# A change to a kernel

A Trainium2 kernel in raw Bass. Each change is traced through the code before it is run; then its result is given, and at the end why.

## The inputs

From the reference program:

~~~python
D_MODEL = 1024
BATCH = 1
SEQ = 1024
DEPTH = 2
GRID_W = 64
HEAD_DIM = 64
N_BRANCH = 4
BRANCH_W = 256
Q_BLOCK = 128
ROPE_THETA = 10000.0
EPS = 1e-6
NEG_INF = -1e30
MLA_HEADS = 4
MLA_Q_LORA = 256
MLA_KV_LORA = 128
MLA_NOPE = 64
MLA_ROPE = 32
MLA_V = 64
GQA_HEADS = 4
GQA_KV_HEADS = 2
DIL_PATTERNS = ((128, 1), (512, 4), (2048, 16))
DIL_GROUPS = 3
DIL_HEADS = 4
WIN_HEADS = 4
WIN_KV_HEADS = 2
WIN_HALF = 128
WIN_BLOCK = 128
T5_BUCKETS = 32
T5_MAX_DIST = 1024
T5_HEADS = DIL_GROUPS * DIL_HEADS + WIN_HEADS
IN_WIDTHS = (
    MLA_Q_LORA, MLA_KV_LORA, MLA_ROPE,
    GQA_HEADS * HEAD_DIM, GQA_KV_HEADS * HEAD_DIM, GQA_KV_HEADS * HEAD_DIM,
    DIL_GROUPS * DIL_HEADS * HEAD_DIM, DIL_GROUPS * DIL_HEADS * HEAD_DIM, DIL_GROUPS * DIL_HEADS * HEAD_DIM,
    WIN_HEADS * HEAD_DIM, WIN_KV_HEADS * HEAD_DIM, WIN_KV_HEADS * HEAD_DIM,
    N_BRANCH * BRANCH_W,
    N_BRANCH * D_MODEL,
)
IN_WIDTH = sum(IN_WIDTHS)
_drawn_inputs = setup_inputs
def setup_inputs(seed: int = 0) -> dict:
    key = jax.random.key(seed)
    ks = jax.random.split(key, 16)
    f32 = jnp.float32
    def nrm(k, shape, scale):
        return jax.random.normal(k, shape, f32) * scale
    def gain(k, shape):
        return 1.0 + 0.05 * jax.random.normal(k, shape, f32)
    return {
        "x": nrm(ks[0], (BATCH, SEQ, D_MODEL), 1.0),
        "norm_g": gain(ks[1], (DEPTH, D_MODEL)),
        "w_in": nrm(ks[2], (DEPTH, D_MODEL, IN_WIDTH), D_MODEL ** -0.5),
        "mla_q_norm_g": gain(ks[3], (DEPTH, MLA_Q_LORA)),
        "mla_kv_norm_g": gain(ks[4], (DEPTH, MLA_KV_LORA)),
        "w_mla_q_up": nrm(ks[5], (DEPTH, MLA_Q_LORA, MLA_HEADS * (MLA_NOPE + MLA_ROPE)), MLA_Q_LORA ** -0.5),
        "w_mla_kv_up": nrm(ks[6], (DEPTH, MLA_KV_LORA, MLA_HEADS * (MLA_NOPE + MLA_V)), MLA_KV_LORA ** -0.5),
        "gqa_q_norm_g": gain(ks[7], (DEPTH, HEAD_DIM)),
        "gqa_k_norm_g": gain(ks[8], (DEPTH, HEAD_DIM)),
        "win_sink": nrm(ks[9], (DEPTH, WIN_HEADS), 0.5),
        "t5_table": nrm(ks[10], (T5_BUCKETS, T5_HEADS), 0.2),
        "w_branch": nrm(ks[11], (DEPTH, N_BRANCH, BRANCH_W, D_MODEL), BRANCH_W ** -0.5),
        "w_out": nrm(ks[12], (DEPTH, D_MODEL, D_MODEL), D_MODEL ** -0.5),
        "final_norm_g": gain(ks[13], (D_MODEL,)),
    }
def setup_inputs(seed=0):
    import zlib
    import numpy as np
    out = dict(_drawn_inputs(seed))
    spreads = {}
    factors = {'norm_g': 6.371,
     'mla_q_norm_g': 8.0,
     'mla_kv_norm_g': 8.0,
     'gqa_q_norm_g': 8.0,
     'gqa_k_norm_g': 8.0,
     'win_sink': 8.0,
     't5_table': 4.069}
    for name, (base, spread) in spreads.items():
        noise = np.random.default_rng([zlib.crc32(name.encode()), seed]).standard_normal(out[name].shape)
        drawn = base * np.exp(spread * noise) if base else spread * noise
        out[name] = jnp.asarray(drawn.astype(out[name].dtype))
    for name, factor in factors.items():
        out[name] = (out[name] * factor).astype(out[name].dtype)
    return out
~~~

## The kernel

This version passes the check below. Parts that the changes do not touch are left out, as marked.

~~~python
from contextlib import ExitStack
import numpy as np
import concourse.bass as bass
from concourse import mybir
F32 = mybir.dt.float32
F32R = mybir.dt.float32r
ALU = mybir.AluOpType
ACT = mybir.ActivationFunctionType
AX = mybir.AxisListType
P = 128
S = 1024
D = 1024
# ... lines 13 to 17 left out
BW = 256
BC = BW // P
HD = 64
HEADS = 4
# ... lines 22 to 27 left out
B_OFF = A_W
C_OFF = B_OFF + 512
C_W = 768
D_OFF = C_OFF + 3 * C_W
GATE_OFF = D_OFF + 512
MERGE_OFF = GATE_OFF + NB * BW
# ... lines 34 to 54 left out
def shape_constants():
# ... lines 56 to 58 left out
    for kind, ((half, dilation), stride) in enumerate(zip(PATTERNS + ((WIN, 1),), STRIDES + (1,))):
        onehot[t5_bucket(off * stride), kind, np.arange(TOEP)] = 1.0
        seen = (off * stride % dilation == 0) & (np.abs(off * stride) <= half * dilation)
        mask[kind] = np.where(seen, 0.0, MASKED)
# ... lines 63 to 93 left out
def build(nc, x, norm_g, w_in, q_norm_g, kv_norm_g, w_q_up, w_kv_up, gqa_q_g, gqa_k_g, win_sink,
          t5_table, w_branch, w_out, final_g, c_onehot, c_mask, c_rope_a, c_rope_b, c_ident,
          out):
    with ExitStack() as ctx:
# ... lines 98 to 105 left out
        xres = nc.dram_tensor("xres", [S, D], F32, kind="Internal").ap()
        toep = nc.dram_tensor("toep", [T5_HEADS, P * TOEP], F32, kind="Internal").ap()
        dil_out = nc.dram_tensor("dil_out", [GROUPS, S, BC * 2 * REC], F32, kind="Internal").ap()
# ... lines 109 to 129 left out
        bv = rows_buf[:, 2 * BW:2 * BW + S].rearrange("p (t c) -> p t c", t=ST)
# ... lines 131 to 150 left out
        b_last = rows_buf[:, 2 * BW:2 * BW + 6 * HD]
        yn = rows_buf[:, 0:2 * BW].rearrange("p (b c) -> p b c", b=2)
# ... lines 153 to 210 left out
        ps = ctx.enter_context(nc.psum_tensor("ps", [P, 8, HALF], F32))
# ... lines 212 to 247 left out
        fill_ready = sem("fill_ready")
        fill_freed = sem("fill_freed")
# ... lines 250 to 253 left out
        t_freed_act = sem("t_freed_act")
# ... lines 255 to 260 left out
        stack_rest = sem("stack_rest")
# ... lines 262 to 276 left out
        yh_set = sem("yh_set")
# ... lines 278 to 289 left out
        layer_sems = raw_in + x_in + dil_stored + bias_in + [
            gates_done, gates_ahead, v_rest, pt_high, pair_ready, pair_emptied, w_hi, w_split, params_in,
            upw_in, x_sq, var_set, rstd_set, xn_set, xt_ready, xg_set, xh_set, xl_set, tok_used, tok_ready,
            tok_freed, fill_ready, fill_freed, silu_set, silu_done, t_ready, t_freed_dve, t_freed_act,
# ... lines 294 to 305 left out
        tiles = []
        def tile(parts, branch=None, source="in", kk=None):
            tiles.append((source, parts, branch, kk))
            return len(tiles) - 1
        tgroups = []
        t_counts = {"dve": 0, "act": 0}
        def tgroup(who):
            t_counts[who] += 1
            tgroups.append((who, t_counts[who]))
            return len(tgroups) - 1
        def wait_tbank(eng, g):
            if g >= 2:
                who, n = tgroups[g - 2]
                eng.wait_ge(t_freed_dve if who == "dve" else t_freed_act, n)
        units = []
        o_counts = {"dve": 0, "act": 0}
        def unit(q, k, bias, chunks, who, **more):
            s = len(units)
            w = 2 if bias is None else 1
            ring, size = (2, S) if bias is None else (4, HALF if "sink" in more else 2 * P)
# ... lines 326 to 331 left out
            if bias is None:
# ... lines 333 to 340 left out
        branches = []
        for n in range(NB):
# ... lines 343 to 345 left out
            def gate_tiles(n):
                return [tile([(GATE_OFF + n * BW + c * P, P, 0)]) for c in range(BC)]
            if n < 2:
                b["gate_tiles"] = gate_tiles(n)
            b["passes"] = []
            def merge_tiles(n):
                return [tile([(MERGE_OFF + n * D + c * P, P, 0)], branch=(n, c)) for c in range(KC)]
            if n == 0:
                t = []
                u0 = len(units)
                for st, h, e in ((a, b, c) for a in range(0, ST, 2) for b in range(HEADS) for c in range(2)):
                    unit(aqT[0:QA, h, (st + e) * P:(st + e + 1) * P], akT[0:QA, h, :], None,
                         plain_chunks(lambda j: va[:, j, h, :]), "dve", st=st + e, head=h)
                b["passes"].append(dict(tiles=t, units=(u0, len(units))))
            elif n == 1:
                t = []
                u0 = len(units)
                for st in range(ST):
                    for h in range(HEADS):
                        kv = h // 2
                        unit(bq_stack[:, h, st * P:(st + 1) * P], bk_stack[:, kv, 0, :], None,
                             plain_chunks(lambda j: vb[j][:, kv, :]), "dve", st=st, head=h,
                             k_rest=bk_stack[:, kv, 1, :])
                b["passes"].append(dict(tiles=t, units=(u0, len(units))))
            elif n == 2:
                for g, r in enumerate(STRIDES):
# ... lines 372 to 378 stand in the diff
                        else:
                            nq = L // P
                            windows = [(c, P * j - 64, P) for c in range(r) for j in range(1, nq)]
                            windows += [(c, 0, 64) for c in range(r)] + [(c, L - 64, 64) for c in range(r)]
                        place = {w[:2]: i for i, w in enumerate(windows)}
                        for i in range(8):
                            for e in range(2):
                                cols = slice(e * HD, (e + 1) * HD)
                                if L == P:
                                    k0, nk, b0 = i * P, P, 0
                                    chunks = [(P, 0, cv[hp][:, i, cols])]
                                else:
                                    c, j = divmod(i, L // P)
                                    lo, hi = max(0, j * P - 64), min(L, j * P + 192)
                                    k0, nk, b0 = c * L + lo, hi - lo, lo - (j * P - 64)
                                    chunks, at = [], lo
                                    while at < hi:
                                        m = 64 if at == 0 or at == L - 64 else P
                                        chunks.append((m, at - lo, cv[hp][0:m, place[(c, at)], cols]))
                                        at += m
                                at = min(k0, S - 2 * P)
                                unit(cq_stack[hp][:, e, i * P:(i + 1) * P], ck_stack[hp][e][:, 0, at:at + 2 * P],
                                     table_g[:, hp * 2 + e, b0:b0 + nk], chunks, "act",
                                     st=i, head=hp * 2 + e, e=e, g=g, hp=hp, seen=(k0 - at, nk),
                                     k_rest=ck_stack[hp][e][:, 1, at:at + 2 * P])
                        b["passes"].append(dict(tiles=t, units=(u0, len(units)), g=g, hp=hp, windows=windows))
            else:
# ... lines 406 to 419 left out
                b["passes"].append(dict(tiles=t, units=(u0, len(units)), windows=[(0, P * j, P) for j in range(ST)]))
# ... lines 421 to 423 left out
                b["gate_tiles"] = gate_tiles(n)
            if n == 3:
                branches[2]["merge_tiles"] = merge_tiles(2)
            if n != 2:
                b["merge_tiles"] = merge_tiles(n)
            b["span"] = b["passes"][0]["units"][0], b["passes"][-1]["units"][1]
            branches.append(b)
        branches[1]["tok_tiles"] = next_tok
        out_tiles = [tile([(c * HALF, HALF, 0)], source="out", kk=kk) for c in range(2) for kk in range(4)]
        def lags(u0):
            return (1, 2, 3) if units[u0]["ring"] == 2 else (2, 3, 4)
        PART = 10
        AHEAD = 4
        A_BANKS = [(st + 4) % ST for st in range(ST)]
        GATE_PART = 7
        PREP_PART = 9
# ... lines 440 to 446 stand in the diff
                part = [i for i in range(len(w)) if w[i][2] == rows]
                for i in range(0, len(part), 4):
                    p["v_groups"].append([None, part[i:i + 4], rows])
        def plan_units(u0, u1, y_by_tile, passes=()):
            y = []
            lt, lv, ly = lags(u0)
            for s in range(u0, u1 + ly):
                if u0 <= s - lt < u1:
                    u = units[s - lt]
                    for i in range(0, len(u["chunks"]), 4):
# ... lines 457 to 464 stand in the diff
        def dense_steps(b):
            u0, u1 = b["span"]
            tiles_at_once = 2 if b["n"] == 0 else 1
            for s in range(u0, u1 + 5):
                i = s - u0
                transposed = s - 1 if u0 <= s - 1 < u1 else None
                product = s - 2 if i >= 3 and i % 2 and s - 2 < u1 else None
                folded = s - 3 if i >= 4 and i % 2 == 0 and s - 3 < u1 else None
                tiles = tiles_at_once if i >= 8 and (i - 4) % (4 * tiles_at_once) == 0 else 0
                last = (i - 4) // 4
                yield s, s < u1, transposed, product, folded, range(last - tiles, last)
        def plan_dense(b):
            y = []
            for _, _, transposed, _, _, tiles in dense_steps(b):
                y += [tgroup("dve") for _ in tiles]
                if transposed is not None:
                    u = units[transposed]
                    u["groups"] = [(tgroup("dve"), u["chunks"][i:i + 4]) for i in range(0, ST, 4)]
            return y
        for b in branches:
            n = b["n"]
            if n == 0:
                b["prep"] = {}
                for s in range(ST + 3):
                    if s < ST:
                        b["prep"]["cq", s] = tgroup("dve")
                    if 0 <= s - 3:
                        b["prep"]["q", s - 3] = tgroup("act")
                        b["prep"]["k", s - 3] = tgroup("act")
            for p in b["passes"]:
# ... lines 495 to 502 stand in the diff
            if n == 0:
                prep_next = [(tgroup("dve"), tgroup("dve")) for _ in range(ST)]
        branches[1]["prep"] = prep_next
        def act_groups_before(g):
            return max([n for who, n in tgroups[:g] if who == "act"], default=0)
        fill_bank, fill_freed_at = [], []
        tile_used_at = {}
        merges = toks = silus = copies = rests = 0
        fill_kind, fill_copy = [], []
        for b in branches:
            n = b["n"]
            steps = b["passes"] + [b] if n >= 2 else [b] + b["passes"]
            start = len(fill_bank)
            for p in steps:
                tt = b["gate_tiles"] if p is b else p["tiles"]
                p["gate_fill" if p is b else "fill"] = len(fill_bank)
                for j, t in enumerate(tt):
                    for _ in range(2):
                        i = len(fill_bank) - start
                        if n == 3:
# ... lines 523 to 529 stand in the diff
                            fill_freed_at.append((silu_done, silus))
                        elif kind == "v":
                            copies += 1
                            fill_freed_at.append((fill_freed, copies))
                        else:
                            rests += 1
                            fill_freed_at.append((stack_rest, rests))
                        fill_copy.append((copies, rests, sum(x == "k" for x in fill_kind)))
                    tile_used_at[t] = fill_ready, len(fill_bank)
                if p is not b:
                    p["fill_end"] = len(fill_bank)
        for b in branches:
            for t in b["merge_tiles"]:
                merges += 2
                tile_used_at[t] = mg_ready, merges
        for i, group in enumerate((branches[0]["tok_tiles"], branches[1]["tok_tiles"], out_tiles[:4], out_tiles[4:])):
# ... lines 546 to 552 left out
        def stack_at(p, kind, j, e):
            if "g" in p:
                if kind == "q":
                    return cq_stack[p["hp"]][:, e, :], cq_stack[p["hp"]][:, e, :]
                return ck_stack[p["hp"]][e][:, 0, :], ck_stack[p["hp"]][e][:, 1, :]
            if kind == "q":
# ... lines 559 to 567 left out
        DIL_PER_SLOT = len(branches[2]["passes"]) * 8 // 4
        c_u0 = branches[2]["passes"][0]["units"][0]
        c_u1 = branches[2]["passes"][-1]["units"][1]
        pg_unit = [s for s, u in enumerate(units) if u["bias"] is not None for _ in u["groups"]]
        def loads_by(t):
            return sum(len(tiles[j][1]) + (tiles[j][2] is not None) for j in range(t % 2, t + 1, 2))
# ... lines 574 to 577 left out
        def _(sp):
# ... lines 579 to 591 left out
            with sp.Fori(0, DEPTH) as l:
# ... lines 593 to 603 left out
                def load_tile(t):
                    source, parts, branch, kk = tiles[t]
# ... lines 606 to 608 left out
                    for c0, w, at in parts:
                        if kk is not None:
# ... lines 611 to 615 left out
                    if branch is not None:
# ... lines 617 to 620 left out
                for t in branches[0]["tok_tiles"][:2]:
# ... lines 622 to 633 left out
                for t in branches[0]["tok_tiles"][2:]:
# ... lines 635 to 640 left out
                for b in branches[:2]:
                    for t in b["gate_tiles"] + (branches[1]["tok_tiles"] if b["n"] == 0 else []) + b["merge_tiles"]:
                        load_tile(t)
                dilated, windowed = branches[2:]
                dil_passes = dilated["passes"]
# ... lines 646 to 648 left out
                for i, p in enumerate(dil_passes):
# ... lines 650 to 652 left out
                    for t in p["tiles"]:
                        load_tile(t)
                windowed_tiles = windowed["passes"][0]["tiles"] + windowed["gate_tiles"]
# ... lines 656 to 682 left out
        def _(pe):
            pe.wait_ge(consts_in, 16 * 3)
            for h in range(T5_HEADS):
                kind = h // HEADS
# ... lines 687 to 690 left out
                picks = onehot_r[:, kind * TOEP:(kind + 1) * TOEP]
# ... lines 692 to 694 left out
            with pe.Fori(0, DEPTH) as l:
# ... lines 696 to 715 left out
                def wait_fill(f):
                    if fill_bank[f] in fill_bank[:f]:
                        before = f - 1 - fill_bank[:f][::-1].index(fill_bank[f])
                        pe.wait_ge(*fill_freed_at[before])
                def fill(f, t, half):
# ... lines 721 to 725 left out
                    toks = slice(half * HALF, (half + 1) * HALF)
                    w = (wh, wh, wl)[form][:, t % 2, k, :]
                    ah, al = act or (xh, xl)
                    x_part = (ah, al, ah)[form][:, k - ks[0], toks]
                    return pe.matmul(dst, w, x_part, start=m == 0, stop=m == 3 * len(ks) - 1)
                def fills_part(f0, tt, m0, m1):
                    for m in range(m0, min(m1, 2 * len(tt) * FILL_MMS)):
                        j, i = divmod(m, FILL_MMS)
                        t, f = tt[j // 2], f0 + j
                        if i == 0:
                            pe.wait_ge(w_split, t + 1)
                            wait_fill(f)
                        ins = one_product(ps[:, fill_bank[f], :], t, j % 2, i)
                        if i == FILL_MMS - 1:
                            inc(ins, fill_ready)
# ... lines 741 to 747 stand in the diff
                                           window_tokens(p["windows"][wi], STRIDES[p["g"]] if "g" in p else 1),
# ... lines 749 to 756 stand in the diff
                        h, i = divmod(m, mms)
                        t = branches[2]["merge_tiles"][h // 2]
                        count = 4 * KC + h
                        if i == 0:
                            pe.wait_ge(w_split, t + 1)
                            if h:
                                pe.wait_ge(sig_set, count)
                        if i == FILL_MMS and h:
                            pe.wait_ge(mg_done, count)
                        if i < FILL_MMS:
                            one_product(ps[:, 2, :], t, h % 2, i)
                        else:
                            ins = one_product(ps[:, 3, :], t, h % 2, i - FILL_MMS, range(KC, WSLOT), (yh, yl))
                            if i == mms - 1:
                                inc(ins, mg_ready)
# ... lines 772 to 792 left out
                tok_a = branches[0]["tok_tiles"]
# ... lines 794 to 808 left out
                def logits(s):
                    u = units[s]
                    for c in range(0, u["k"].shape[1], HALF):
# ... lines 812 to 814 left out
                        ins = pe.matmul(dst, u["q"], u["k"][:, c:c + w], start=True, stop=rest is None)
                        if rest is not None:
# ... lines 817 to 826 left out
                def values(s, u0):
# ... lines 828 to 833 left out
                    for g, chunks in u["groups"]:
                        who, count = tgroups[g]
                        pe.wait_ge(t_freed_dve if who == "dve" else t_freed_act, count)
# ... lines 837 to 846 left out
                def dense_attention(b):
                    y = iter(b["y"])
                    for s, begins, transposed, product, folded, tiles in dense_steps(b):
# ... lines 850 to 853 left out
                        for st in tiles:
# ... lines 855 to 857 left out
                        if product is not None:
# ... lines 859 to 861 left out
                            pe.wait_ge(t_freed_dve, tgroups[u["groups"][-1][0]][1])
# ... lines 863 to 866 left out
                        if folded is not None:
# ... lines 868 to 872 left out
                        if transposed is not None:
                            transposes(transposed)
                        if not begins and s - b["span"][1] < 4:
                            i = s - b["span"][1]
                            pe.wait_ge(exp_done, s if i == 0 else b["span"][1])
                            if b["n"] == 0:
                                pe.wait_ge(w_split, branches[1]["tok_tiles"][0] + 1)
                                tok_step(branches[1]["tok_tiles"][0], 0, i, i, HALF)
# ... lines 881 to 895 left out
                for b in branches:
                    n = b["n"]
                    p = b["passes"][0]
                    u0, u1 = b["span"]
# ... lines 900 to 902 left out
                    for i, t in enumerate(b["gate_tiles"] if n == 1 else []):
                        pe.wait_ge(w_split, t + 1)
                        for half in range(2):
                            pe.wait_ge(mg_done, merged - 3 + 2 * i + half)
                            fill(f + 2 * i + half, t, half)
                    if n == 3:
                        for j, t in enumerate(p["tiles"][:3]):
                            pe.wait_ge(w_split, t + 1)
                            for half in range(2):
                                fill(p["fill"] + 2 * j + half, t, half)
                        for st in range(ST):
                            pe.wait_ge(yn_set, st // 4 + 1)
                            y_transposes(branches[2]["y"][st], yc[:, st // 4, st % 4, :])
                    f = p["fill"]
                    for j, t in enumerate(p["tiles"]):
                        if n == 3 and j < 3:
                            continue
                        pe.wait_ge(w_split, t + 1)
                        for half in range(2):
# ... lines 922 to 930 stand in the diff
                            for half in range(2):
                                fill(b["gate_fill"] + 2 * i + half, t, half)
                            if i == 0:
                                for v in range(len(p["v_groups"])):
                                    value_transposes(p, v)
                        pe.wait_ge(silu_done, 4 * 2 * BC)
                    if n == 0:
                        pe.wait_ge(upw_in, 32)
                        for s in range(ST + 3):
                            fills_part(b["gate_fill"], b["gate_tiles"], PREP_PART * s, PREP_PART * (s + 1))
                            if s < ST:
                                g = b["prep"]["cq", s]
                                pe.wait_ge(cq_set, s + 1)
                                wait_tbank(pe, g)
                                for j in range(3):
                                    ins = pe.transpose(ps[:, 4 + g % 2, j * P:(j + 1) * P],
                                                       araw[:, s, j * P:(j + 1) * P], ident[:, :])
                                inc(ins, t_ready)
                            if 0 <= s - 1 < ST:
                                i = s - 1
                                pe.wait_ge(t_freed_dve, tgroups[b["prep"]["cq", i]][1])
# ... lines 952 to 971 left out
                    if n < 2:
                        if n == 0:
                            pe.wait_ge(t_freed_act, tgroups[b["prep"]["k", ST - 1]][1])
                        else:
                            pe.wait_ge(t_freed_dve, tgroups[b["prep"][ST - 1][1]][1])
                        pe.wait_ge(*fill_freed_at[p["fill_end"] - 1])
                    else:
                        wait_operands(p)
                        if n == 3:
                            pe.wait_ge(yl_set, 2 * 3)
                    if n < 2:
                        dense_attention(b)
                    y = iter(b["y"])
                    ring = units[u0]["ring"]
                    lt, lv, ly = lags(u0)
                    if n >= 2:
                        for s in range(u0, u1 + ly):
                            k, i = divmod(s - u0, 16)
                            if s < u1:
                                if n == 2 and k and i == 0:
                                    wait_operands(b["passes"][k])
                                if s - 2 >= u0:
# ... lines 994 to 1007 stand in the diff
                            if n == 3 and s < u1:
                                merge_part(15 * (s - u0), 15 * (s - u0 + 1))
                            if n == 3 and 0 <= s - u1 < 2:
                                pe.wait_ge(nm_set, u1)
                                merge_gate_ahead(b, s - u1)
                            if n != 2 and u0 <= s - ly < u1 and units[s - ly]["head"] == HEADS - 1:
                                v = units[s - ly]
                                pe.wait_ge(o_freed_dve, v["o_count"])
                                y_transposes(next(y), yn[:, v["st"] % 2, :])
                        for v in units[u1 - 2:u1]:
                            pe.wait_ge(o_freed_dve if v["who"] == "dve" else o_freed_act, v["o_count"])
                    if n == 2:
                        pe.wait_ge(nm_set, u1)
                        merged += 2 * KC
                        continue
                    if n == 3:
                        pe.wait_ge(mg_done, merged)
                    pe.wait_ge(exp_done, b["passes"][-1]["units"][1])
                    last_y = b["y"][-1]
                    pe.wait_ge(t_freed_dve, tgroups[last_y][1])
                    pe.wait_ge(t_freed_act, act_groups_before(last_y))
                    if n == 0:
                        tok_product(branches[1]["tok_tiles"], 512, lambda kk, st: None, tok_ready, ahead=4, kks_ahead=1)
                        pe.wait_ge(tok_freed, 2 * ST)
                        pe.wait_ge(v_rest, 2 * ST)
                    for i, t in enumerate(b["merge_tiles"]):
                        pe.wait_ge(w_split, t + 1)
                        for half in range(2):
# ... lines 1036 to 1047 left out
                            if n == 0 and i >= 4:
                                st = 2 * (i - 4) + half
                                pe.wait_ge(rope_set, ST + st + 1)
                                for g, heads in zip(branches[1]["prep"][st], (range(4), range(4, 6))):
# ... lines 1052 to 1071 left out
        def _(act):
# ... lines 1073 to 1081 left out
            with act.Fori(0, DEPTH) as l:
                inc = counts.inc
                chain = Chain(act, act_chain, counts)
                def empty_group(g, dst, src, scale=1.0):
                    act.wait_ge(t_ready, g + 1)
                    inc(act.activation(dst, src, ACT.Copy, scale=scale), t_freed_act)
# ... lines 1088 to 1097 left out
                def exps(s, u0):
# ... lines 1099 to 1101 left out
                    if u["bias"] is None:
# ... lines 1103 to 1112 left out
                    if u.get("sink"):
                        i = s - branches[3]["passes"][0]["units"][0]
# ... lines 1115 to 1117 left out
                def dilated_out(s):
# ... lines 1119 to 1126 left out
                    g, hp, st = u["g"], u["hp"], u["st"]
                    r = STRIDES[g]
                    dst = dil_out[g, :, hp * 2 * REC:(hp + 1) * 2 * REC].rearrange("(l c) f -> c l f", c=r)
# ... lines 1130 to 1135 left out
                def empty_fill(p, j, n):
                    f = p["fill"] + j
                    j, half = divmod(j, 2)
                    kind = fill_kind[f]
                    act.wait_ge(fill_ready, f + 1)
                    bank = ps[:, fill_bank[f], :]
                    if kind == "v":
                        inc(act.activation(vT[:, half * HALF:(half + 1) * HALF], bank, ACT.Copy), fill_freed)
                        return
                    place, seen = fill_tokens(p, half)
                    for e in range(2):
                        own = slice(e * HD, (e + 1) * HD)
                        high = stack_at(p, kind, j, e)[0]
                        inc(act.activation(place(high[own, :]), seen(bank[own, :]), ACT.Copy,
                                           scale=-SCALE if kind == "q" else 1.0), stack_high)
                    if kind == "k":
                        for e in range(2):
                            own, other = slice(e * HD, (e + 1) * HD), slice((1 - e) * HD, (2 - e) * HD)
                            high = stack_at(p, kind, j, e)[0]
                            ins = act.activation(place(high[other, :]), seen(bank[own, :]), ACT.Copy)
                        inc(ins, stack_twice)
                def empty_values(p, v, n):
                    g, idx, rows = p["v_groups"][v]
                    dst = cv[p["hp"]] if n == 2 else bv
                    empty_group(g, dst[0:rows, idx[0]:idx[0] + len(idx), :],
                                ps[0:rows, 4 + g % 2, 0:len(idx) * P].rearrange("p (t c) -> p t c", c=P))
# ... lines 1162 to 1175 left out
                    act.wait_ge(mg_done, 6 * KC + 2 * k + 2)
                    inc(act.activation(xh[:, k, :], acc_m[:, k, :], ACT.Copy), xh_set)
                def split_high(n):
                    act.wait_ge(t_freed_dve, tgroups[branches[n]["y"][-1]][1])
                    for half in range(2):
                        toks = slice(half * HALF, (half + 1) * HALF)
                        inc(act.activation(yh[:, :, toks], gs[:, :, toks], ACT.Copy), yh_set)
                merged = 0
                for b in branches:
                    n = b["n"]
                    if n in (1, 2):
                        act.wait_ge(mg_done, merged)
                    if n == 1:
                        for j in range(2 * BC):
                            silu_sigmoid(b, j)
                    p = b["passes"][0]
# ... lines 1192 to 1200 stand in the diff
                            empty_fill(p, j, n)
                        split_high(2)
                        for j in (6, 7):
                            empty_fill(p, j, n)
                        for j in range(2):
                            silu_sigmoid(b, j)
                        for v in range(len(p["v_groups"])):
                            empty_values(p, v, n)
                        for j in range(2, 2 * BC):
                            silu_sigmoid(b, j)
                    if n == 0:
                        for s in range(1, ST + 4):
                            for j in range(2 * BC):
                                if s == emptied_in(j, PREP_PART):
                                    silu_sigmoid(b, j)
                            if s - 1 < ST:
# ... lines 1217 to 1237 left out
                    u0, u1 = b["span"]
                    lt, lv, ly = lags(u0)
                    if n < 2:
                        for s, begins, transposed, product, _, _ in dense_steps(b):
                            if product is not None:
                                pair = product // 2
                                act.wait_ge(pair_ready, pair + 1)
                                if pair >= 2:
                                    act.wait_ge(pv_done, 2 * pair - 2)
                                inc(act.activation(pair_out[:, pair % 2, :], units[product]["product"], ACT.Copy),
                                    pair_emptied)
                            if transposed is not None:
                                for i, (g, _) in enumerate(units[transposed]["groups"]):
                                    act.wait_ge(t_ready, g + 1)
                                    e = transposed % 2
                                    inc(act.activation(pt_hi[:, 4 * i:4 * i + 4, e * P:(e + 1) * P],
                                                       ps[:, 4 + g % 2, :].rearrange("p (j t) -> p j t", t=P),
                                                       ACT.Copy), pt_high)
                            if begins:
                                exps(s, u0)
                    if n >= 2:
# ... lines 1259 to 1268 stand in the diff
                                        silu_sigmoid(b, j)
                            if n == 3 and s > u0 and (s - u0) % 2 == 0 and s - u0 <= 4 * KC:
                                h = (s - u0) // 2 - 1
                                merge_gate(4 * KC + h, 2, sig_mid[:, h % 2, :], 2)
                            if s < u1:
# ... lines 1274 to 1281 stand in the diff
                                        if pg >= 2:
# ... lines 1283 to 1288 stand in the diff
                            inc(act.activation(d_exp, d_arg, ACT.Exp), dil_exp)
                            if half == 0:
                                for j in range(2):
                                    empty_fill(branches[3]["passes"][0], j, 3)
                    if n == 2:
                        merged += 2 * KC
                        continue
                    split_high(n)
                    if n == 0:
                        for st in range(ST):
                            act.wait_ge(tok_ready, ST + st + 1)
                            act.activation(b_rows[st], ps[:, st, 0:BW + P], ACT.Copy)
                            inc(act.activation(vb[st][:, :, 0:HD], ps[:, st, BW + P:].rearrange("p (h c) -> p h c", h=2),
                                               ACT.Copy), tok_freed)
                    act.wait_ge(yl_set, 2 * (n + 1))
                    for i in range(2 * KC):
# ... lines 1305 to 1309 left out
                        if n == 0 and i >= KC:
                            st = i - KC
                            for g, high in zip(branches[1]["prep"][st], (bq_stack, bk_stack[:, :, 0, :])):
# ... lines 1313 to 1335 left out
        def _(dve):
# ... lines 1337 to 1344 left out
            for h in range(T5_HEADS):
                kind = h // HEADS
# ... lines 1347 to 1349 left out
                dve.tensor_tensor(toep_rows[h % len(toep_rows)], ps[:, h % 2, :], maskrow[:, kind * TOEP:(kind + 1) * TOEP],
# ... lines 1351 to 1355 left out
            with dve.Fori(0, DEPTH) as l:
# ... lines 1357 to 1389 left out
                def maxima(s, u0):
# ... lines 1391 to 1399 left out
                    if u["bias"] is None:
# ... lines 1401 to 1412 left out
                def outputs(s):
                    u = units[s]
                    dve.wait_ge(exp_done, s + 1)
                    if u.get("sink"):
                        i = s - branches[3]["passes"][0]["units"][0]
                        step(dve.tensor_tensor(ssum[:, s % U_MAX:s % U_MAX + 1], ssum[:, s % U_MAX:s % U_MAX + 1], esink[:, i:i + 1], ALU.add))
                    step(dve.reciprocal(rs[:, s % U_MAX:s % U_MAX + 1], ssum[:, s % U_MAX:s % U_MAX + 1]))
                    dve.wait_ge(pv_done, (s | 1) + 1 if u["bias"] is None else s + 1)
# ... lines 1421 to 1447 left out
                def stack_rests(p, f):
                    j, half = divmod(f - p["fill"], 2)
                    kind = fill_kind[f]
                    if kind == "v":
# ... lines 1452 to 1456 left out
                    if kind == "k":
                        dve.wait_ge(stack_twice, twice)
                    for e in range(2):
                        own, other = slice(e * HD, (e + 1) * HD), slice((1 - e) * HD, (2 - e) * HD)
                        high, rest = stack_at(p, kind, j, e)
                        dve.wait_ge(stack_high, base + e + 1)
                        if kind == "q":
# ... lines 1464 to 1483 left out
                for b in branches:
# ... lines 1485 to 1488 left out
                    if n == 0:
# ... lines 1490 to 1495 left out
                        for s in range(ST + 4):
# ... lines 1497 to 1507 left out
                            for j in range(2 * BC):
                                if s == emptied_in(j, PREP_PART):
# ... lines 1510 to 1537 left out
                    u0, u1 = b["span"]
# ... lines 1539 to 1541 left out
                    lt, lv, ly = lags(u0)
                    highs = 2 * u0
                    for s, begins, transposed, _, folded, tiles in dense_steps(b) if n < 2 else []:
                        for st in tiles:
# ... lines 1546 to 1548 left out
                        if transposed is not None:
# ... lines 1550 to 1558 left out
                        if folded is not None:
                            outputs(folded - 1)
                            outputs(folded)
                    if n == 2:
                        for f in range(b["passes"][0]["fill"], b["passes"][0]["fill_end"]):
                            stack_rests(b["passes"][0], f)
                    if n >= 2:
                        for s in range(u0, u1 + ly):
                            if n == 2 and s < u1 and (s - u0) % 32 == 0:
                                dve.wait_ge(bias_in[(s - u0) // 32], 16 * HEADS)
                            if s < u1:
                                maxima(s, u0)
                            if u0 <= s - lv < u1 and n != 2:
                                outputs(s - lv)
                            if u0 <= s - lt < u1:
                                for g, chunks in units[s - lt]["groups"]:
                                    if tgroups[g][0] == "dve":
# ... lines 1576 to 1588 left out
                            if n != 2 and u0 <= s - ly < u1 and units[s - ly]["head"] == HEADS - 1:
# ... lines 1590 to 1594 left out
                            if n == 2 and k + 1 < len(b["passes"]):
                                after = b["passes"][k + 1]
                                for j in range(2 * len(after["tiles"])):
                                    if i == emptied_in(j):
                                        stack_rests(after, after["fill"] + j)
                            if n == 2 and s >= u1 - 16:
                                for j in range(2 * BC):
                                    if s - (u1 - 16) == emptied_in(j, GATE_PART):
                                        silu(b, j)
                    if n == 2:
                        windowed = branches[3]["passes"][0]
                        for half in range(2):
# ... lines 1607 to 1634 left out
                            if half == 0:
                                for f in range(windowed["fill"], windowed["fill"] + 2):
# ... lines 1637 to 1639 left out
                        for f in range(windowed["fill"] + 2, windowed["fill"] + 6):
# ... lines 1641 to 1649 left out
                    if n == 0:
                        for st in range(ST):
                            dve.wait_ge(tok_freed, ST + st + 1)
                            inc(dve.tensor_tensor(vb[st][:, :, HD:], ps[:, st, BW + P:].rearrange("p (h c) -> p h c", h=2),
                                                  vb[st][:, :, 0:HD].bitcast(F32), ALU.subtract), v_rest)
                    for i in range(2 * KC):
# ... lines 1656 to 1666 left out
                        if n == 0 and c >= 4:
                            for st in (2 * (c - 4) + half,):
# ... lines 1669 to 1690 left out
                                if st >= 1:
                                    dve.wait_ge(t_ready, branches[1]["prep"][st - 1][1] + 1)
# ... lines 1693 to 1700 left out
                        if n == 0 and c >= 4:
                            st = i - KC
                            gq, gk = branches[1]["prep"][st]
# ... lines 1704 to 1733 left out
        def _(pool):
# ... lines 1735 to 1737 left out
            with pool.Fori(0, DEPTH) as l:
                inc = counts.inc
                highs = 0
                ahead_tiles = branches[1]["merge_tiles"][:2] + branches[3]["merge_tiles"][:1]
                def split(t):
                    nonlocal highs
                    source, parts, branch, kk = tiles[t]
                    w = sum(p[1] for p in parts)
                    pool.wait_ge(raw_in[t % 2], 16 * loads_by(t))
                    if kk is not None:
# ... lines 1748 to 1752 left out
                    else:
                        parts = [tuple(a[:, t % 2, 0:WSLOT if branch is not None else KC, 0:w] for a in (wraw, wh, wl))]
# ... lines 1755 to 1767 left out
                for t in range(len(tiles)):
                    split(t)
                    if t == branches[0]["gate_tiles"][0]:
                        power(0, 0, 2 * ST)
                    if t == branches[0]["merge_tiles"][4]:
# ... lines 1773 to 1795 left out
def kernel(**inputs):
# ... lines 1797 to 1801 left out
    for name, a in given + list(shape_constants().items()):
        arrays[f"in_{name}_dram"] = a
        args.append(nc.dram_tensor(f"in_{name}_dram", a.shape, mybir.dt.from_np(a.dtype), kind="ExternalInput").ap())
    args.append(nc.dram_tensor("out_0_dram", (1, S, D), F32, kind="ExternalOutput").ap())
# ... lines 1806 to 1808 left out
~~~

## The check

Each version is built for the chip and then run in the instruction-level simulator with its race detector on. The run must end, and the outputs must be finite and agree with the reference within bounds. A version can fail by a data race, a semaphore race, a deadlock, NaN or inf, wrong values, a read of memory that it has not written, or a refusal by the build. The simulator fills memory that was never written with NaN and refuses most reads of bytes that still belong to an earlier tile.

## Change 1, to the kernel above

~~~diff
--- before.py
+++ after.py
@@ -372,7 +372,7 @@
                     L = S // r
                     table_g = bias_mid if g == 1 else biasb
                     for hp in range(2):
-                        t = [tile([(C_OFF + w * C_W + g * BW + hp * P, P, 0)]) for w in (2, 0, 1)]
+                        t = [tile([(C_OFF + w * C_W + g * BW + hp * P, P, 0)]) for w in (1, 0, 2)]
                         u0 = len(units)
                         if L == P:
                             windows = [(c, 0, P) for c in range(r)]
@@ -440,7 +440,6 @@
         FILL_MMS = 3 * KC
         def emptied_in(j, part=PART):
             return (FILL_MMS * (j + 1) - 1) // part + 1
-        V_STEP = emptied_in(1) + 2
         def plan_values(p):
             w = p["windows"]
             for rows in (P, 64):
@@ -457,8 +456,8 @@
                         u["groups"].append((tgroup("dve"), u["chunks"][i:i + 4]))
                 if passes:
                     p, i = divmod(s - u0, 16)
-                    if p + 1 < len(passes) and 0 <= i - V_STEP < len(passes[p + 1]["v_groups"]):
-                        passes[p + 1]["v_groups"][i - V_STEP][0] = tgroup("act")
+                    if p < len(passes) and i < len(passes[p]["v_groups"]):
+                        passes[p]["v_groups"][i][0] = tgroup("act")
                 if y_by_tile and u0 <= s - ly < u1 and units[s - ly]["head"] == HEADS - 1:
                     y.append(tgroup("dve"))
             return y
@@ -495,8 +494,9 @@
                 p["v_groups"] = []
                 if n >= 2:
                     plan_values(p)
-            for v in b["passes"][0]["v_groups"]:
-                v[0] = tgroup("act")
+            if n == 3:
+                for v in b["passes"][0]["v_groups"]:
+                    v[0] = tgroup("act")
             b["y"] = plan_dense(b) if n < 2 else plan_units(*b["span"], n != 2, b["passes"] if n == 2 else ())
             if n == 2:
                 b["y"] = [tgroup("dve") for _ in range(ST)]
@@ -523,7 +523,7 @@
                             fill_bank.append((0, 1, 2, 3, 6, 7)[i % 6])
                         else:
                             fill_bank.append(i % 4 if n != 2 or p is steps[0] else 2 + i % 2)
-                        kind = "gate" if p is b else ("vqk"[j] if n == 2 else "kqqv"[j])
+                        kind = "gate" if p is b else ("kqv"[j] if n == 2 else "kqqv"[j])
                         fill_kind.append(kind)
                         if kind == "gate":
                             silus += 1
@@ -741,7 +741,7 @@
                 def value_transposes(p, v):
                     g, idx, rows = p["v_groups"][v]
                     if v == 0:
-                        pe.wait_ge(*fill_freed_at[p["fill"] + (1 if "g" in p else 7)])
+                        pe.wait_ge(*fill_freed_at[p["fill"] + (5 if "g" in p else 7)])
                     wait_tbank(pe, g)
                     for i, wi in enumerate(idx):
                         ins = pe.transpose(ps[0:rows, 4 + g % 2, i * P:(i + 1) * P],
@@ -749,8 +749,11 @@
                                            ident[:, :])
                     inc(ins, t_ready)
                 def wait_operands(p):
-                    pe.wait_ge(t_freed_act, tgroups[p["v_groups"][-1][0]][1])
-                    pe.wait_ge(*fill_freed_at[p["fill"] + 5])
+                    if "g" not in p:
+                        pe.wait_ge(t_freed_act, tgroups[p["v_groups"][-1][0]][1])
+                    pe.wait_ge(*fill_freed_at[p["fill"] + (3 if "g" in p else 5)])
+                    if p is branches[2]["passes"][0]:
+                        pe.wait_ge(*fill_freed_at[p["fill"] + 5])
                 def merge_part(m0, m1):
                     mms = 3 * WSLOT
                     for m in range(m0, m1):
@@ -922,9 +925,6 @@
                             if n == 2 and j < 2:
                                 pe.wait_ge(mg_done, merged - 3 + 2 * j + half)
                             fill(f + 2 * j + half, t, half)
-                        if n == 2 and j == 1:
-                            for v in range(len(p["v_groups"])):
-                                value_transposes(p, v)
                     if n == 3:
                         for i, t in enumerate(b["gate_tiles"]):
                             pe.wait_ge(w_split, t + 1)
@@ -994,14 +994,16 @@
                                     pe.wait_ge(nm_set, s - 1)
                                 logits(s)
                             if u0 <= s - lv < u1:
+                                if n == 2 and (s - lv - u0) % 16 == 0:
+                                    pe.wait_ge(t_freed_act, tgroups[b["passes"][(s - lv - u0) // 16]["v_groups"][-1][0]][1])
                                 values(s - lv, u0)
                             if u0 <= s - lt < u1:
                                 transposes(s - lt)
                             if n == 2 and s < u1:
+                                if i < len(b["passes"][k]["v_groups"]):
+                                    value_transposes(b["passes"][k], i)
                                 if k + 1 < len(b["passes"]):
                                     after = b["passes"][k + 1]
-                                    if 0 <= i - V_STEP < len(after["v_groups"]):
-                                        value_transposes(after, i - V_STEP)
                                     fills_part(after["fill"], after["tiles"], PART * i, PART * (i + 1))
                                 else:
                                     fills_part(b["gate_fill"], b["gate_tiles"], GATE_PART * i, GATE_PART * (i + 1))
@@ -1192,9 +1194,6 @@
                     if n == 2:
                         for j in range(2 * len(p["tiles"])):
                             empty_fill(p, j, n)
-                            if j == 3:
-                                for v in range(len(p["v_groups"])):
-                                    empty_values(p, v, n)
                     if n == 3:
                         act.wait_ge(yn_set, 2)
                         for j in range(2, 6):
@@ -1259,10 +1258,6 @@
                         for s in range(u0, u1 + lv):
                             k, i = divmod(s - u0, 16)
                             after = b["passes"][k + 1] if n == 2 and k + 1 < len(b["passes"]) else None
-                            if after:
-                                for j in range(2 * len(after["tiles"])):
-                                    if i == emptied_in(j):
-                                        empty_fill(after, j, n)
                             if n == 2 and k == len(b["passes"]) - 1:
                                 for j in range(2 * BC):
                                     if i == emptied_in(j, GATE_PART):
@@ -1274,8 +1269,8 @@
                                 exps(s, u0)
                             if u0 <= s - lv and n == 2:
                                 dilated_out(s - lv)
-                            if after and 0 <= i - V_STEP < len(after["v_groups"]):
-                                empty_values(after, i - V_STEP, n)
+                            if n == 2 and s < u1 and i < len(b["passes"][k]["v_groups"]):
+                                empty_values(b["passes"][k], i, n)
                             if u0 <= s - lt < u1:
                                 for g, chunks in units[s - lt]["groups"]:
                                     if tgroups[g][0] == "act":
@@ -1283,6 +1278,10 @@
                                             act.wait_ge(pv_done, pg_unit[pg - 2] + 1)
                                         empty_group(g, ptsb[:, pg % 2, :], ps[:, 4 + g % 2, :])
                                     pg += 1
+                            if after:
+                                for j in range(2 * len(after["tiles"])):
+                                    if i == emptied_in(j):
+                                        empty_fill(after, j, n)
                     if n == 2:
                         for half in range(2):
                             act.wait_ge(dil_diff, half + 1)
~~~

### Trace

1. Hunks in order.
 - Tile order of a dilated pass: columns v,q,k become k,q,v.
 - `V_STEP` is removed.
 - `plan_units` gives pass k's own value groups at its steps i = 0, 1, 2 instead of the next pass's groups later.
 - Preallocation of pass 0 groups is kept for n == 3 only.
 - The kind string becomes "kqv", which alters `fill_freed_at` and `fill_copy`.
 - `value_transposes` waits on fill +5.
 - `wait_operands` waits on +3, drops the value wait for dilated passes, and adds +5 for pass 0.
 - PE: the pre-phase value transposes go. A `t_freed_act` wait precedes the first `values` of each pass. Value transposes run at i of the same pass.
 - ACT: the pre-phase `empty_values` goes, `empty_values` runs at i of the same pass, and `empty_fill(after)` moves to the step's end.
 - Touched: `vT`, `cv[hp]`, the c stacks, banks 0-5, `fill_freed`, `stack_rest`, `t_freed_act`, `t_ready`.

2. Do weights and kinds agree? The old order `(2, 0, 1)` went with "vqk", so w=2 is v, 0 is q and 1 is k. The new `(1, 0, 2)` goes with "kqv". SP loads `p["tiles"]` in order, Pool splits by index, and PE fills in order. They agree.

3. Group counts. g=0 (L=1024): 7 full windows and 2 of 64 give 2+1=3 groups. A stride of 4 (L=256): 4 full and 8 half windows give 1+2=3. L=128: 8 windows give 2. All therefore fall in i = 0..2. The STRIDES line is left out, but these follow from the branches printed. Each unit has at most 3 chunks, so one group.

4. Does the planned group order match PE? The plan at step s takes T(s-2), then V(i). PE runs `transposes(s - lt)`, then `value_transposes(b["passes"][k], i)`. Guard in the plan: `p < len(passes)`, so s >= u1 gives p=6 and is excluded; PE and ACT have `s < u1`. For pass 0 the sequence is V0, V1, T0, V2, T1. T0 waits on V0 through `t_freed_act`, V2 on V1, and T1 on T0 through `t_freed_dve`. ACT runs `empty_values` before the loop over `groups`, but those groups are `tgroup("dve")`, so ACT's only groups in this branch are V ones, in plan order. The counts hold.

5. Is `cv` complete before it is read? The first `values` of pass k is at i=3, since lv=3. There `(s - lv - u0) % 16 == 0` waits for the last V group's count. PE issued V2 at i=2 and ACT empties it at i=2. Without this wait the read would race. The wait closes it.

6. Is `cv[hp]` overwritten while still read? At steps 0..2 of pass k, PE still runs values of units 13..15 of pass k-1, which use the other hp. Pass k-2, with the same hp, finished its values at i=2 of pass k-1. ACT's write waits on `t_ready` from a later PE transpose, and the Trainium skill's TensorE page states matmuls complete in program order. Closed.

7. `vT`: for pass k+1, ACT writes it at `emptied_in(4)` = 119//10+1 = 12 and `emptied_in(5)` = 143//10+1 = 15. PE reads at steps 0..2 of pass k+1 after fill +5, which is now the second v half, `(fill_freed, copies)`. The next overwrite at i=12 waits `fill_ready` from matmuls issued after those transposes. For the last pass the next writer is the windowed pass's v fill, after the dilated span. Closed for `vT` under its own name. Its allocation is left out, so aliases cannot be judged.

8. Pass 0 banks: fills use 0,1,2,3,0,1, so v now sits in banks 0 and 1 last. Fill 4 waits for k half 0 through `wait_fill`, freed by DVE after ACT's highs. Could the first logits overwrite unread v banks? `wait_operands` waits only for +3, a `stack_rest` count that says nothing of v. The added `if p is branches[2]["passes"][0]` waits +5, `fill_freed`, whose count also covers +4. Closed.

9. Later banks: fills alternate 2 and 3. The first fill of pass k+2, at i=0 of pass k+1, waits v half 0, emptied at i=12 of pass k. Half 1 is emptied at i=15. The gate fills after pass 5 wait in the same way. Stack readiness: +3 is q half 1, `emptied_in(3)` = 10, with its rest written at DVE step 10; `stack_rest` rises in fill order, so k is covered as well. Logits at step 0 of the next pass are safe.

10. Rests with k first: `fill_copy` counts rests and k kinds up to and including the current fill. k waits on `stack_twice`, which ACT increments after both cross copies. The exact arithmetic for `base` and `twice` is left out; the branch with "kqqv" also begins with k through the same function, and the counters are cumulative. For q, DVE waits `base + e + 1` and reads partitions of the half ACT has finished. The Trainium skill's PSUM page says different quadrants of one bank do not collide.

11. Deadlock: does moving `empty_fill` to the end of the ACT step create a cycle? Fill 0 ends in PE step 2 (m=23). ACT empties it at the end of step 3, DVE rests follow at the end of step 3, and PE needs the bank at m=48, step 4. ACT step 3 needs maxima(3), pv of unit s-3 (PE step 3) and no later PE step. PE step 3's values wait on ACT step 2's V2, which needs T and V2 from PE step 2. At the boundary, PE step 0 waits for v half 1, from ACT step 15, which needs the fill ended in PE step 14 (m=143) and exps(15). No edge returns.

12. Does ACT hold up V0 in pass 0? ACT empties all six fills before the span: v halves need fills 4 and 5, which need DVE's k rests, and DVE runs `stack_rests` over pass 0 before its loop. PE blocks at `wait_operands` only until these end. No cycle.

13. Stack reuse: k for pass k+1 is written at i=3 into the hp of pass k-1, whose logits preceded step 0. In pass 0, ACT first passes `mg_done, merged`. The WAR is ordered by `fill_ready`.

14. n == 3: its value groups are still preallocated, and its `+7` and `+5` waits are unchanged. Branch 2's `y` groups are allocated after its units as before. Any use of `V_STEP` in omitted lines is not shown; every printed use is removed.

15. Weighing: the riskiest new access is the `values` read of `cv` three steps into a pass, closed by the `t_freed_act` wait; next is pass 0's logits over banks 0 and 1, closed by the +5 wait. No fault was met; what remains is aliasing in left-out allocations. The forecast is a pass.

Verdict before the run: it passes the check (chance of passing: 85 in 100).

### Result

The version passed the check.

## Why change 1 passed

A near version failed with a data race:

~~~text
PsumBankConflict: PSUM bank conflict (core 0): PE WRITE(ps) and the earlier Activation READ(ps) both use PSUM bank 0, partitions 0-31, and nothing orders them: the earlier instruction is Activation instruction #394 and engine PE is only synchronized with Activation instructions through #393.
Prior Instruction I-9872 : ACT Activation wait:S[fill_ready]>=13 out=[dt.float32@prob_set+1024:[[2048, 128], [1, 512]]] in=[dt.float32@ps_set:[[4096, 128], [1, 512]], 0, 1, 0] func=ActivationFunctionType.Copy  update:S[fill_freed]++1
[cut]
~~~

From that version to this one:

~~~diff
--- before.py
+++ after.py
@@ -753,4 +753,6 @@
                         pe.wait_ge(t_freed_act, tgroups[p["v_groups"][-1][0]][1])
                     pe.wait_ge(*fill_freed_at[p["fill"] + (3 if "g" in p else 5)])
+                    if p is branches[2]["passes"][0]:
+                        pe.wait_ge(*fill_freed_at[p["fill"] + 5])
                 def merge_part(m0, m1):
                     mms = 3 * WSLOT
~~~

Pass 0 was the weak spot. Its fills use banks 0, 1, 2, 3, 0, 1, and "kqv" puts the two v halves last, in banks 0 and 1. `wait_operands` now waits only for fill +3, the second q half, counted in `stack_rest`; that says nothing about Activation's copies of v into `vT`. The next PE work is `logits`, and the `value_transposes` wait on +5 comes after it in step 0.

The near version lacks only the line `if p is branches[2]["passes"][0]:` and its `pe.wait_ge(*fill_freed_at[p["fill"] + 5])`. Its message names an Activation read of bank 0 with `wait:S[fill_ready]>=13` and `update:S[fill_freed]++1`. Four gate fills in each of branches 0 and 1 make 8, so the wait for 13 is fill +4, v half 0. PE was synchronized through #393, and #394 is that copy. The PE writer is not printed; likely it is the first `logits`.

With the line, the in-order Activation count at +5 covers +4 too. Later passes fill only banks 2 and 3, and their v copies are waited for before reuse.

The rule is the message's: two engines on one PSUM bank and partitions need an order. The Trainium skill's PSUM page states the same hazard for the chip, per bank and quadrant. The passing version on a chip: not run.

The trace in hindsight. The forecast was right. Step 8 decided it: it asked whether the first logits could overwrite unread v banks, noted that `stack_rest` at +3 "says nothing of v", and closed this with the added +5 wait. The near run confirms that exact hazard, in bank 0. Steps 10 and 15 left open the `base` and `twice` arithmetic and the aliases of `vT`; the message places that copy's output in `prob_set`, and the pass settles both for the simulator only. Step 8 also rested on the left-out bank choice in `unit`.

To carry over. When fills are reordered so that another kind ends in banks the next phase writes, check that the wait before that phase covers the last reader of each bank, since a count on one semaphore (`stack_rest`) need not cover copies counted on another (`fill_freed`).
